# A change to a kernel

A Trainium2 kernel in Tile. Each change is traced through the code before it is run; then its result is given, and at the end why.

## The inputs

From the reference program:

~~~python
D_MODEL = 1024
BATCH = 1
SEQ = 1024
DEPTH = 4
N_MIXERS = 4
EPS = 1e-6
CONV_WIDTH = 1024
CONV_K = 3
FOX_HEADS = 8
FOX_HEAD_DIM = 128
FOX_WIDTH = FOX_HEADS * FOX_HEAD_DIM
Q_BLOCK = 128
GDN_HEADS = 8
GDN_HEAD_DIM = 128
GDN_WIDTH = GDN_HEADS * GDN_HEAD_DIM
GDN_CONV_K = 4
GDN_CHUNK = 64
SWA_HEADS = 16
SWA_KV_HEADS = 4
SWA_GROUP = SWA_HEADS // SWA_KV_HEADS
SWA_HEAD_DIM = 64
SWA_WIDTH = SWA_HEADS * SWA_HEAD_DIM
SWA_KV_WIDTH = SWA_KV_HEADS * SWA_HEAD_DIM
WINDOW = 128
ROPE_THETA = 10000.0
N_CONV_LAYERS = (DEPTH + 3) // 4
N_FOX_LAYERS = (DEPTH + 2) // 4
N_GDN_LAYERS = (DEPTH + 1) // 4
N_SWA_LAYERS = DEPTH // 4
kernel_name = "hybrid_interleaved_mixers"
_drawn_inputs = setup_inputs
def setup_inputs(seed: int = 0) -> dict:
    key = jax.random.key(seed)
    ks = jax.random.split(key, 24)
    f32 = jnp.float32
    D = D_MODEL
    def lin(k, shape):
        return jax.random.normal(k, shape, f32) * (shape[-2] ** -0.5)
    x = jax.random.normal(ks[0], (BATCH, SEQ, D), f32)
    offset = jax.random.randint(ks[1], (BATCH, 1), 0, 1024, dtype=jnp.int32)
    positions = offset + jnp.arange(SEQ, dtype=jnp.int32)[None, :]
    norm_w = 1.0 + 0.1 * jax.random.normal(ks[2], (DEPTH, D), f32)
    final_norm_w = 1.0 + 0.1 * jax.random.normal(ks[3], (D,), f32)
    conv_w_in = lin(ks[4], (N_CONV_LAYERS, D, 4 * CONV_WIDTH))
    conv_w_conv = jax.random.normal(ks[5], (N_CONV_LAYERS, CONV_K, CONV_WIDTH), f32) * (CONV_K ** -0.5)
    conv_w_out = lin(ks[6], (N_CONV_LAYERS, CONV_WIDTH, D))
    fox_w_in = lin(ks[7], (N_FOX_LAYERS, D, 4 * FOX_WIDTH + FOX_HEADS))
    fox_b_f = jax.random.uniform(ks[8], (N_FOX_LAYERS, FOX_HEADS), f32, 1.0, 5.0)
    fox_w_out = lin(ks[9], (N_FOX_LAYERS, FOX_WIDTH, D))
    gdn_w_in = lin(ks[10], (N_GDN_LAYERS, D, 4 * GDN_WIDTH + 2 * GDN_HEADS))
    gdn_w_conv = jax.random.normal(ks[11], (N_GDN_LAYERS, GDN_CONV_K, 3 * GDN_WIDTH), f32) * (GDN_CONV_K ** -0.5)
    gdn_a_log = jnp.log(jax.random.uniform(ks[12], (N_GDN_LAYERS, GDN_HEADS), f32, 1.0, 16.0))
    dt = jnp.exp(jax.random.uniform(ks[13], (N_GDN_LAYERS, GDN_HEADS), f32, math.log(1e-3), math.log(1e-1)))
    gdn_dt_bias = dt + jnp.log(-jnp.expm1(-dt))
    gdn_norm_w = 1.0 + 0.1 * jax.random.normal(ks[14], (N_GDN_LAYERS, GDN_HEAD_DIM), f32)
    gdn_w_out = lin(ks[15], (N_GDN_LAYERS, GDN_WIDTH, D))
    swa_w_in = lin(ks[16], (N_SWA_LAYERS, D, 2 * SWA_WIDTH + 2 * SWA_KV_WIDTH))
    swa_sinks = 0.5 * jax.random.normal(ks[17], (N_SWA_LAYERS, SWA_HEADS), f32)
    swa_w_out = lin(ks[18], (N_SWA_LAYERS, SWA_WIDTH, D))
    return {"x": x, "positions": positions, "norm_w": norm_w, "final_norm_w": final_norm_w,
            "conv_w_in": conv_w_in, "conv_w_conv": conv_w_conv, "conv_w_out": conv_w_out,
            "fox_w_in": fox_w_in, "fox_b_f": fox_b_f, "fox_w_out": fox_w_out,
            "gdn_w_in": gdn_w_in, "gdn_w_conv": gdn_w_conv, "gdn_a_log": gdn_a_log, "gdn_dt_bias": gdn_dt_bias,
            "gdn_norm_w": gdn_norm_w, "gdn_w_out": gdn_w_out,
            "swa_w_in": swa_w_in, "swa_sinks": swa_sinks, "swa_w_out": swa_w_out}
def setup_inputs(seed=0):
    import zlib
    import numpy as np
    out = dict(_drawn_inputs(seed))
    spreads = {}
    factors = {'swa_sinks': 22.402}
    for name, (base, spread) in spreads.items():
        noise = np.random.default_rng([zlib.crc32(name.encode()), seed]).standard_normal(out[name].shape)
        drawn = base * np.exp(spread * noise) if base else spread * noise
        out[name] = __import__('jax').numpy.asarray(drawn.astype(out[name].dtype))
    for name, factor in factors.items():
        out[name] = (out[name] * factor).astype(out[name].dtype)
    return out
~~~

## The kernel

This version passes the check below. Parts that the changes do not touch are left out, as marked.

~~~python
import itertools
import math
from contextlib import ExitStack
import numpy as np
import concourse.bass as bass
import concourse.tile as tile
from concourse import bass_utils, mybir
from concourse.masks import make_identity
from concourse._compat import with_exitstack
F32 = mybir.dt.float32
F32R = mybir.dt.float32r
I32 = mybir.dt.int32
# ... lines 13 to 17 left out
P = 128
D = 1024
S = 1024
NC_ = D // P
NH = 2
HT = S // NH
# ... lines 24 to 27 left out
def finish(steps):
    while True:
# ... lines 30 to 33 left out
class Core:
    def __init__(self, ctx, tc, a):
# ... lines 36 to 40 left out
        self.wp = ec(tc.tile_pool(name="wp", bufs=1))
        self.wk = ec(tc.tile_pool(name="wk", bufs=1))
# ... lines 43 to 45 left out
        self.hhi = [[self.act.tile([P, HT], F32R, name=f"hhi{c}_{h}") for h in range(NH)] for c in range(NC_)]
        self.hlo = [[self.act.tile([P, HT], F32R, name=f"hlo{c}_{h}") for h in range(NH)] for c in range(NC_)]
        self.Y = [[self.act.tile([P, HT], F32, name=f"y{c}_{h}") for h in range(NH)] for c in range(NC_)]
        self.xd = [[self.dram.tile([P, HT], F32, name=f"xd{c}_{h}") for h in range(NH)] for c in range(NC_)]
# ... lines 50 to 59 left out
    def params(self):
        nc, a = self.nc, self.a
        rows = [("norm_w", 4 * NC_), ("conv_w_conv", 3 * NC_), ("gdn_norm_w", 1), ("final_norm_w", NC_)]
        nr = sum(r for _, r in rows)
        prow = self.tmp("hf", 2)[:nr, :P]
        self.pcol, at = {}, 0
# ... lines 66 to 70 left out
        taps = self.tmp("hf", 2)[:96, :P]
# ... lines 72 to 87 left out
    def psum(self, tag, bufs=None):
        n = {"pj": 3, "tr": 2}.get(tag, 1) if bufs is None else bufs
        return self.ps.tile([P, 512], F32, name="ps_" + tag, tag=tag, bufs=n)
    def load_w(self, src, cols=P, eng=None):
        return [self.load_wk(src[j * 512:(j + 1) * 512, :], cols, eng) for j in range(2)]
    def load_wk(self, src, cols, eng=None):
        return self.split_w(self.raw_wk(src, cols), cols, eng)
    def raw_wk(self, src, cols):
        raw = self.wp.tile([P, 4, P], F32, name="wraw", bufs=3)
        self.nc.sync.dma_start(out=raw[:, :, :cols], in_=src.rearrange("(c p) n -> p c n", p=P))
        return raw
    def split_w(self, raw, cols, eng=None):
        nc = self.nc
        hi = self.wp.tile([P, 4, P], F32R, name="whi", bufs=WB)
        lo = self.wp.tile([P, 4, P], F32R, name="wlo", bufs=WB)
        nc.scalar.copy(hi[:, :, :cols], raw[:, :, :cols])
        (eng or nc.gpsimd).tensor_tensor(lo[:, :, :cols], raw[:, :, :cols], hi[:, :, :cols].bitcast(F32), op=ALU.subtract)
        return hi, lo
    def proj(self, w, half, m=P):
        return finish(self.proj_steps(w, half, m))
    def proj_steps(self, w, half, m=P, ps=None, cs=range(NC_)):
        nc = self.nc
        ps = self.psum("pj") if ps is None else ps
        for c in cs:
            hi, lo = w[c // 4]
            hi, lo = hi[:, c % 4, :m], lo[:, c % 4, :m]
            xhi, xlo = self.hhi[c][half], self.hlo[c][half]
            nc.tensor.matmul(ps[:m, :], hi, xhi, start=(c == 0), stop=False)
            nc.tensor.matmul(ps[:m, :], hi, xlo, start=False, stop=False)
            nc.tensor.matmul(ps[:m, :], lo, xhi, start=False, stop=(c == NC_ - 1))
            yield 64
        return ps
    def tmp(self, name, bufs=1):
        return self.wk.tile([P, HT], F32, name=name, tag=name, bufs=bufs)
    def gate2(self, w, c, half):
        finish(self.gate2_steps(w, c, half))
    def gate2_steps(self, w, c, half):
        nc = self.nc
        ps = yield from self.proj_steps(w, half)
# ... lines 127 to 137 stand in the diff
        nc.vector.tensor_scalar(ms[:, :n], ssq_ps, 1.0 / D, EPS, op0=ALU.mult, op1=ALU.add)
        rs = self.small.tile([P, 8], F32, name="rs")
        nc.gpsimd.tensor_tensor(rs[:, :n], ms[:, :n], self.mhalf[:, :n], op=ALU.pow)
        return rs
    def rms_rows(self, rs):
        nc = self.nc
        dg = self.tmp("acc").rearrange("p (b k) -> p b k", k=P)
        nc.vector.tensor_tensor(
            dg, self.ident[:, :].unsqueeze(1).broadcast_to([P, 4, P]),
            rs[:, 0:4].unsqueeze(2).broadcast_to([P, 4, P]), op=ALU.mult)
        rb = self.psum("tr")
        nc.tensor.matmul(rb, self.ones, dg[:, :, :], start=True, stop=True)
        return rb
    def norm_half(self, layer, half, rs):
# ... lines 152 to 158 stand in the diff
            eng = nc.gpsimd if c % 2 else nc.vector
            eng.tensor_tensor(self.hlo[c][half], hf, self.hhi[c][half].bitcast(F32), op=ALU.subtract)
    def start(self, layer, wsrc, st):
        nc = self.nc
        x = self.a["x"]
        E = mybir.EngineType
        scratch = itertools.cycle(("t", "cs", "sz"))
        xb, raws = [], []
        for b in range(8):
            xb.append(st.tile([P, D], F32, name="xb", bufs=8))
            n = 2 if b == 3 else 1
            for q in range(n):
                qs = slice(q * D // n, (q + 1) * D // n)
                nc.sync.dma_start(out=xb[b][:, qs], in_=x[0, b * P:(b + 1) * P, qs])
            if b == 3:
                prow = self.params()
            for i in {3: (0, 1, 2), 7: (3,)}.get(b, ()) if wsrc else ():
                raws.append(self.raw_wk(wsrc[i // 2][i % 2 * 512:(i % 2 + 1) * 512, :], P))
        self.pre = []
        ssqs, rss, pts = [], [], [{}, {}]
        def stats(half, b, qs, q):
            src = xb[half * 4 + b][:, qs]
            jk = st.tile([P, D], mybir.dt.bfloat16, name=f"jk{q}", bufs=1)[:, qs]
            ssq = ssqs[half][:, b, q:q + 1]
            if q:
                nc.vector.tensor_tensor_reduce(jk, src, src, 1.0, 0.0, ALU.mult, ALU.add, ssq)
            else:
# ... lines 186 to 197 left out
        with self.tc.manual_schedule(engines={E.PE, E.Activation, E.DVE}):
            for half in range(NH):
                ssqs.append(self.small.tile([P, 4, 2], F32, name="ssq"))
            for c, t in enumerate(("sc", "sc", "ov", "pj", "pj", "pj")):
# ... lines 202 to 217 left out
            for half in range(NH):
                lows = []
                for c in range(NC_ + 1):
                    if c < NC_:
                        hf = st.tile([P, HT], F32, name=next(scratch), bufs=2)
                        nc.vector.scalar_tensor_tensor(
                            hf, self.Y[c][half], self.col("norm_w", layer * NC_ + c), rb, op0=ALU.mult, op1=ALU.mult)
                        nc.scalar.copy(self.hhi[c][half], hf)
                        arrive(half, c + (2 if half else AHEAD))
                        lows.append((c, hf))
                    if c:
                        e, hf = lows.pop(0)
                        nc.vector.tensor_tensor(self.hlo[e][half], hf, self.hhi[e][half].bitcast(F32), op=ALU.subtract)
# ... lines 231 to 241 left out
    def residual(self, c):
        for half in range(NH):
            self.nc.sync.dma_start(out=self.xd[c][half], in_=self.Y[c][half])
    def out_half(self, half, wload, nxt, last):
        nc = self.nc
        acc = self.tmp("acc")
# ... lines 248 to 250 left out
        for fo in range(0 if half else 3):
            w = wload(fo)
            early.append((w, (yield from self.proj_steps(w, half, cs=range(NC_ - 1)))))
        if early:
            yield 0
        for fo in range(NC_):
            xr = self.tmp("xr", 2)
            nc.sync.dma_start(out=xr, in_=self.xd[fo][half])
            if early:
                w, ps = early.pop(0)
                ps = yield from self.proj_steps(w, half, ps=ps, cs=(NC_ - 1,))
            else:
                ps = yield from self.proj_steps(wload(fo), half)
            y = self.Y[fo][half]
            nc.vector.tensor_tensor(y, ps, xr, op=ALU.add)
            if not last:
                nc.sync.dma_start(out=self.xd[fo][half], in_=y)
            if fo == 0:
                nc.scalar.activation(acc, y, AF.Square)
            else:
                sq = self.tmp("hf", 2)
                nc.scalar.activation(sq, y, AF.Square)
                nc.vector.tensor_tensor(acc, acc, sq, op=ALU.add)
            if last:
                nc.scalar.mul(y, y, self.col("final_norm_w", fo))
            if last and fo == 4:
                for b in range(4):
                    ots[b] = self.fin.tile([P, D], F32, name="ot", bufs=8)
                    pt = self.out_rows(half, b, 0)
                    if b % 2:
# ... lines 281 to 287 stand in the diff
        rs = self.rstd_from(st[:, 0:4], 4)
        if not last:
            yield -4
            self.norm_half(nxt, half, rs)
            yield -3
            return
        pts = [self.out_rows(half, b, 1) for b in range(4)]
        for q in range(2):
            for b in range(4):
                t0 = half * HT + b * P
                r = rs[:, b:b + 1]
                o = ots[b][:, q * 512:(q + 1) * 512]
                src = pts[b] if q else o
                if b % 2:
                    nc.scalar.mul(o, src, r)
                else:
                    nc.vector.tensor_scalar(o, src, r, None, op0=ALU.mult)
                nc.sync.dma_start(out=out[0, t0:t0 + P, q * 512:(q + 1) * 512], in_=o)
    def out_rows(self, half, b, q):
        pt = self.psum("tr") if b % 2 else self.psum("sc", 2)
        for c in range(4):
            self.nc.tensor.transpose(pt[:, c * P:(c + 1) * P], self.Y[q * 4 + c][half][:, b * P:(b + 1) * P], self.ident)
        return pt
def layer_conv(k, out):
    nc = k.nc
    w_in = k.a["conv_w_in"][0]
    with k.tc.tile_pool(name="cv", bufs=2) as p:
        k.start(0, [w_in[:, j * 1024:j * 1024 + P] for j in (1, 2)], p)
        for f in range(NC_):
            names = ("c", "v", "b", "z")
            off = {"b": 0, "c": 1, "v": 2, "z": 3}
            w = {}
            for n in names:
                c0 = off[n] * 1024 + f * P
                w[n] = k.pre.pop(0) if k.pre else k.load_w(w_in[:, c0:c0 + P])
# ... lines 323 to 344 left out
            def one_z(h, t):
                ps = k.proj(w["z"], h)
                if f == NC_ - 1:
                    for c in range(f):
                        k.split_y(c, h)
# ... lines 350 to 368 left out
            else:
                for h in range(2):
                    one_b(h, t[h])
                    one_z(h, t[h])
                    k.split_y(f, h)
    yield
def layer_fox(k, out):
# ... lines 376 to 378 left out
    wload = lambda j, hd: k.load_w(w_in[:, j * 1024 + hd * P:j * 1024 + (hd + 1) * P])
    with k.tc.tile_pool(name="fx", bufs=1) as p:
        def keys(w, h):
            ps = yield from k.proj_steps(w, h)
            hi = p.tile([P, HT], F32R, name="khi", bufs=3)
            lo = p.tile([P, HT], F32R, name="klo", bufs=3)
            nc.scalar.copy(hi, ps)
            nc.vector.tensor_tensor(lo, ps, hi.bitcast(F32), op=ALU.subtract)
            return hi, lo
        def queries(w, h):
            ps = yield from k.proj_steps(w, h)
            hi = p.tile([P, HT], F32R, name="qhi", bufs=2)
            lo = p.tile([P, HT], F32R, name="qlo", bufs=2)
            nc.scalar.mul(hi, ps, -sc)
            nc.vector.scalar_tensor_tensor(lo, ps, -sc, hi.bitcast(F32), op0=ALU.mult, op1=ALU.subtract)
            return hi, lo
        def wvalues(hd):
            w = []
            c0 = 2048 + hd * P
            for j in range(4):
                rows = w_in[j * 256:(j + 1) * 256, :].rearrange("(c p) n -> p c n", p=P)
                if hd:
                    raw = k.wp.tile([P, 2, 256], F32, name="wraw", bufs=3)
                    hi = k.wp.tile([P, 2, 256], F32R, name="whi", bufs=WB)
# ... lines 403 to 411 left out
                nc.gpsimd.tensor_tensor(lo, raw, hi.bitcast(F32), op=ALU.subtract)
                w.append((hi, lo))
            return w
        def values(w, b, fl):
# ... lines 416 to 418 left out
            for c in range(NC_):
                xhi, xlo = k.hhi[c][b // 4][:, tok], k.hlo[c][b // 4][:, tok]
# ... lines 421 to 427 left out
            nc.vector.scalar_tensor_tensor(lo, ps[:, 0:256], 0.5, hi.bitcast(F32), op0=ALU.mult, op1=ALU.subtract)
# ... lines 429 to 431 left out
        wk_, wq = wload(1, 0), wload(0, 0)
        ks0 = [(yield from keys(wk_, 0))]
        qs0 = [(yield from queries(wq, 0))]
# ... lines 435 to 443 left out
        def gates():
# ... lines 445 to 448 left out
            nc.vector.scalar_tensor_tensor(fl, fl, 0.0, ab, op0=ALU.min, op1=ALU.subtract)
# ... lines 450 to 461 left out
        for hd in range(8):
            if hd == 0:
                ks, qs = ks0, qs0
                wv = wvalues(0)
                ks.append(finish(keys(wk_, 1)))
                qs.append(finish(queries(wq, 1)))
                vs = [values(wv, b, fl) for b in range(8)]
                gates()
            else:
                wk_, wq = wload(1, hd), wload(0, hd)
                ks = [finish(keys(wk_, h)) for h in range(NH)]
                qs = [finish(queries(wq, h)) for h in range(NH)]
# ... lines 474 to 481 left out
            wz = wload(3, hd)
            for h in range(NH):
                k.gate2(wz, hd, h)
                if hd == 7:
                    for c in range(7):
                        k.split_y(c, h)
            for j in range(4):
# ... lines 489 to 493 left out
                for kk in range(j + 1):
# ... lines 495 to 510 left out
                    nc.vector.tensor_tensor(lo[:, :at], pt[:, :at], hi[:, :at].bitcast(F32), op=ALU.subtract)
# ... lines 512 to 520 left out
                if hd == 7 and j % 2 == 1:
                    k.split_y(7, j // 2)
def fox_probs(k, p, i, qs, ks, c_b, c_m):
# ... lines 524 to 553 left out
    for t, (lg, w) in enumerate(out):
# ... lines 555 to 560 left out
    return [lg for lg, _ in out]
def rope_tables(k, p):
    nc = k.nc
    tabs = [[k.dram.tile([P, HT], F32, name=f"tab{j}_{h}") for h in range(NH)] for j in range(2)]
# ... lines 565 to 571 left out
    for h in range(NH):
# ... lines 573 to 592 left out
def layer_swa(k, out):
    nc = k.nc
    w_in = k.a["swa_w_in"][0]
    with k.tc.tile_pool(name="sw", bufs=1) as p:
        tab = [[p.tile([P, HT], F32, name=f"rt{j}_{h}") for h in range(NH)] for j in range(2)]
        for h in range(NH):
# ... lines 599 to 609 left out
        def rope(w, h, scale):
            ps = yield from k.proj_steps(w, h)
            a = p.tile([P, HT], F32, name="ra", bufs=2)
            if scale == 1.0:
                nc.scalar.copy(a, ps)
            else:
                nc.scalar.mul(a, ps, scale)
            b = p.tile([P, HT], F32, name="rb", bufs=1)
            for d0, s0 in ((0, 32), (32, 0), (64, 96), (96, 64)):
                nc.sync.dma_start(out=b[d0:d0 + 32, :], in_=a[s0:s0 + 32, :])
            nc.gpsimd.tensor_tensor(a, a, tab[0][h], op=ALU.mult)
            nc.vector.tensor_tensor(b, b, tab[1][h], op=ALU.mult)
            nc.vector.tensor_tensor(a, a, b, op=ALU.add)
            return a
        vv = [p.tile([P, 4, P], F32R, name=f"vv{b}") for b in range(8)]
        def values(half):
            for b in range(4 * half, 4 * half + 4):
                ps = k.psum("pj")[:, :256]
                tok = slice((b % 4) * P, (b % 4 + 1) * P)
                for c in range(NC_):
                    xhi, xlo = k.hhi[c][half][:, tok], k.hlo[c][half][:, tok]
                    hi, lo = wv[c // 2][0][:, c % 2, :], wv[c // 2][1][:, c % 2, :]
                    nc.tensor.matmul(ps, xhi, hi, start=(c == 0), stop=False)
                    nc.tensor.matmul(ps, xhi, lo, start=False, stop=False)
                    nc.tensor.matmul(ps, xlo, hi, start=False, stop=(c == NC_ - 1))
                pv4 = ps.rearrange("p (v d) -> p v d", d=64)
                nc.scalar.mul(vv[b][:, :, 0:64], pv4, 0.5)
                nc.vector.scalar_tensor_tensor(vv[b][:, :, 64:128], pv4, 0.5, vv[b][:, :, 0:64].bitcast(F32),
                                               op0=ALU.mult, op1=ALU.subtract)
# ... lines 639 to 645 stand in the diff
                src = slice(u * 64, u * 64 + 64)
                for o in range(2):
                    eng = nc.scalar.copy if o else nc.vector.tensor_copy
                    eng(kh[u][o * 64:o * 64 + 64, :], a[src, :])
                nc.vector.tensor_tensor(kl[src, :], a[src, :], kh[u][src, :].bitcast(F32), op=ALU.subtract)
            kk[m, h] = kh, kl
        def queries(w, g, h):
            odd = g // 2 % 2
            a = yield from rope(w, h, -0.125)
            pair = []
            for u in range(2):
                q = p.tile([P, HT], F32R, name="qst", bufs=4)
                src = slice(u * 64, u * 64 + 64)
                hs = slice(odd * 64, odd * 64 + 64)
                ls = slice(64 - odd * 64, 128 - odd * 64)
                nc.scalar.copy(q[hs, :], a[src, :])
                if u == odd:
                    hsrc = q[hs, :]
                else:
                    hr = p.tile([P, HT], F32R, name="hr", bufs=1)
                    nc.vector.tensor_copy(hr[src, :], a[src, :])
                    hsrc = hr[src, :]
                nc.vector.tensor_tensor(q[ls, :], a[src, :], hsrc.bitcast(F32), op=ALU.subtract)
                pair.append(q)
            qs[g, h] = pair
        wload = lambda c0: k.load_w(w_in[:, c0:c0 + P])
# ... lines 672 to 688 stand in the diff
        wq = {0: wload(0)}
        for h in range(NH):
            yield from keys(wk_, h)
            split_keys(0, h)
            yield from queries(wq[0], 0, h)
        wv = []
        for j in range(4):
            raw = k.wp.tile([P, 2, 256], F32, name="wraw", bufs=3)
            nc.sync.dma_start(out=raw, in_=w_in[j * 256:(j + 1) * 256, 1280:1536].rearrange("(c p) n -> p c n", p=P))
            hi = k.wp.tile([P, 2, 256], F32R, name="whi", bufs=WB)
            lo = k.wp.tile([P, 2, 256], F32R, name="wlo", bufs=WB)
            nc.scalar.copy(hi, raw)
            nc.gpsimd.tensor_tensor(lo, raw, hi.bitcast(F32), op=ALU.subtract)
            wv.append((hi, lo))
        for h in range(NH):
            values(h)
        wz[0] = wload(1536)
        finish(k.gate2_steps(wz[0], 0, 0))
        wq[1] = wload(P)
        with k.tc.manual_schedule(engines={mybir.EngineType.PE}):
            blks = {}
            def stage(n):
                if n in blks and next(blks[n], None) == "end":
                    del blks[n]
            def slot(fill, units):
                bud[0] += units
                while bud[0] > 0:
                    if fill is out and held[0]:
                        bud[0] = 0
                        return
                    c = next(fill, None)
                    if not c:
                        held[0], bud[0] = c == 0, 0
                        return c is None
                    bud[0] -= c
            bud, held = [0], [False]
            for n in range(64 + 4):
                g, i = n // 8, n % 8
                if i == 0 and g < 8:
                    if n:
                        finish(fill)
                    fill, bud[0] = window(g), 0
                if n == 64:
                    for c in range(7):
                        k.split_y(c, 1)
                if n < 64:
# ... lines 735 to 743 stand in the diff
                            k.split_y(7, 0)
                            held[0] = False
# ... lines 746 to 753 stand in the diff
                        slot(out, 64)
        k.split_y(7, 1)
def swa_block(k, p, g, i, q, kk, vv, sk, band):
    nc = k.nc
    kv = g // 2
    hs = slice((kv % 2) * 64, (kv % 2) * 64 + 64)
    qsl = slice((i % 4) * P, (i % 4 + 1) * P)
    kbs = [i - 1, i] if i else [0]
    n = len(kbs) * P
    ps = k.psum("sc", 2).rearrange("p (u n) -> p u n", u=2)
    lg = p.tile([P, HT], F32, name="lg", bufs=3).rearrange("p (u n) -> p u n", u=2)
    st = k.small.tile([P, 4, 2], F32, name="st", bufs=6)
    runs = []
    for kb in kbs:
        if runs and runs[-1][0] == kb // 4:
            runs[-1][2] += P
        else:
            runs.append([kb // 4, (kb % 4) * P, P])
    for u in range(2):
        at = 0
        for h, k0, w in runs:
            kh, kl = kk[g // 4, h]
            nc.tensor.matmul(ps[:, u, at:at + w], q[u][:, qsl], kh[kv % 2][:, k0:k0 + w], start=True, stop=False)
            nc.tensor.matmul(ps[:, u, at:at + w], q[u][hs, qsl], kl[hs, k0:k0 + w], start=False, stop=True)
            at += w
    for u in range(2):
# ... lines 780 to 798 left out
    nc.vector.tensor_tensor(lo[:, :2 * n], pt[:, :2 * n], hi[:, :2 * n].bitcast(F32), op=ALU.subtract)
    yield
    ov = k.psum("ov")
    for j, kb in enumerate(kbs):
# ... lines 803 to 814 left out
class Gdn:
    def __init__(self, k, p):
# ... lines 817 to 819 left out
        dt = lambda nm: [[k.dram.tile([P, HT], F32, name=f"{nm}{hd}_{h}") for h in range(NH)] for hd in range(8)]
        self.kT_d, self.kd_d, self.E_d = dt("gkT"), dt("gkd"), dt("gE")
        self.LT_d = [[k.dram.tile([4 * 129, P], F32, name=f"gLT{hd}_{h}") for h in range(NH)] for hd in range(8)]
        self.T_d = [[k.dram.tile([P, 32 * 32], F32, name=f"gT{b}_{t}") for t in range(2)] for b in range(2)]
# ... lines 824 to 826 left out
    def gate_setup(self):
# ... lines 828 to 839 left out
        self.br_d = [[k.dram.tile([1, HT], F32, name=f"gbr{hd}_{h}") for h in range(NH)] for hd in range(8)]
# ... lines 841 to 843 left out
    def gates(self):
# ... lines 845 to 847 left out
        for h in range(NH):
            ps = yield from k.proj_steps(self.wg, h, 16)
# ... lines 850 to 856 left out
        tmp = p.tile([P, 8, 8, 8], F32, name="qT", bufs=2)
        x, e, wt, q, eg = (tmp[:, i] for i in range(5))
# ... lines 859 to 867 left out
        nc.vector.scalar_tensor_tensor(wt, wt, -1.0, e, op0=ALU.add, op1=ALU.subtract)
# ... lines 869 to 871 left out
        nc.vector.tensor_tensor(x, x, e, op=ALU.subtract)
# ... lines 873 to 878 left out
        G = tmp[:, 5]
# ... lines 880 to 883 left out
        nc.vector.tensor_tensor(flat(cols[:, 3]), ps[:, 64:128], flat(G), op=ALU.subtract)
# ... lines 885 to 887 left out
        for i, src in enumerate((G, eg)):
            nc.tensor.transpose(ps[0:64, 128 + i * P:128 + (i + 1) * P], flat(src), k.ident)
        for i, dst in enumerate((self.g_d, self.eg_d)):
# ... lines 891 to 900 left out
    def conv_steps(self, w, grp, h, name, bufs, cut=False):
        k, p, nc = self.k, self.p, self.nc
        ps = yield from k.proj_steps(w, h)
# ... lines 904 to 914 left out
        for j, eng in ((2, nc.vector), (1, nc.vector), (0, nc.vector)):
            eng.scalar_tensor_tensor(u, cb[:, j:j + HT], tap(j), u, op0=ALU.mult, op1=ALU.add)
# ... lines 917 to 952 left out
    def keys(self, hd, h, w):
        k, p, nc = self.k, self.p, self.nc
        b4 = lambda t: t.rearrange("p (c d) -> p c d", d=P)
        kr = yield from self.conv_steps(w, 8 + hd, h, "kT", NB, cut=True)
        yield
        nc.sync.dma_start(out=self.kT_d[hd][h], in_=kr)
        yield
        pt = self.to_tokens(kr)
        rk = self.sumsq(pt, "rk")
        nc.vector.tensor_scalar(rk, rk, EPS, None, op0=ALU.add)
        nc.gpsimd.tensor_tensor(rk, rk, k.mhalf[:, 0:4], op=ALU.pow)
        kq = p.tile([P, 4, 4], F32, name="kq", bufs=3)
        nc.vector.tensor_tensor(kq, self.cols[:, :, hd, h * 4:(h + 1) * 4],
                                rk.unsqueeze(1).broadcast_to([P, 4, 4]), op=ALU.mult)
        yield
        kd = p.tile([P, 4, P], F32, name="vb", bufs=2)
        for c in range(4):
            nc.scalar.mul(kd[:, c, :], pt[:, c, :], kq[:, 3, c:c + 1])
        nc.sync.dma_start(out=self.kd_d[hd][h], in_=kd)
        nc.gpsimd.tensor_copy(self.kg[:, hd * 2 + h, :], kq[:, 2, :])
        E = self.E.pop((hd, h))
        nc.gpsimd.tensor_tensor(b4(E), b4(E), rk.unsqueeze(2).broadcast_to([P, 4, P]), op=ALU.mult)
        nc.sync.dma_start(out=self.E_d[hd][h], in_=E)
        yield
        pb = k.psum("ov")
        nc.tensor.transpose(pb[0:4, 0:P], kq[:, 0, :], k.ident)
        row = p.tile([P, P], F32, name="sn", bufs=3)[0:4]
        nc.scalar.copy(row, pb[0:4, 0:P])
        nc.sync.dma_start(out=self.br_d[hd][h].rearrange("o (c t) -> (o c) t", t=P), in_=row)
        yield
        br = p.tile([P, HT], F32, name="qT", bufs=2)
        nc.sync.dma_start(out=br, in_=self.br_d[hd][h].broadcast_to([P, HT]))
        yield
        nc.gpsimd.tensor_tensor(br, br, E, op=ALU.mult)
        yield
        pa = k.psum("sc", 2)
        for c in range(4):
            cs = slice(c * P, (c + 1) * P)
            nc.tensor.matmul(pa[:, cs], kr[:, cs], kr[:, cs], start=True, stop=True)
        LT = p.tile([P, HT], F32, name="LT", bufs=3)
        nc.vector.tensor_tensor(LT, pa, br, op=ALU.mult)
        nc.sync.dma_start(out=self.chunks(self.LT_d[hd][h]), in_=LT.rearrange("p (c i) -> p c i", i=P))
        yield
        self.blocks(hd, h)
        yield
# ... lines 998 to 1002 left out
        at = (hd % 4) * 32 + h * 16
# ... lines 1004 to 1028 left out
    def advance(self, b, n):
        if b not in self.sol:
            self.sol[b] = self.solve(b, self.U)
        for _ in range(n):
# ... lines 1033 to 1086 left out
    def wload(self, j, hd):
        if hd < 8:
            self.w[j] = self.k.load_w(self.w_in[:, j * 1024 + hd * P:j * 1024 + (hd + 1) * P])
    def prepare(self, hd, h):
        k, p, nc = self.k, self.p, self.nc
        hs = slice(h * HT, (h + 1) * HT)
        LT, TT, T1, kT = self.ahead.pop(0)
# ... lines 1094 to 1098 left out
        def mixed(steps, vals, every):
            n = 0
            while True:
# ... lines 1102 to 1106 left out
                if n == vals:
                    yield from self.values()
                if every and n % every == 0:
                    yield from itertools.islice(mg, 1)
        first = hd == 0
        q = yield from mixed(self.conv_steps(self.w[0], hd, h, "qT", 2), LAG, 0 if first else 2)
        if h:
            self.wload(0, hd + 1)
        if not first:
            yield from mg
        v = yield from mixed(self.conv_steps(self.w[2], 16 + hd, h, "cv", 2), 0, 2)
        yield from mg
        if h:
            self.wload(2, hd + 1)
# ... lines 1121 to 1138 left out
        for v, hd, h in self.vals:
            vb = self.p.tile([P, 4, P], F32, name="vb", bufs=2)
            self.nc.vector.tensor_tensor(vb, self.to_tokens(v), self.colb(0, hd, h), op=ALU.mult)
            self.prep[hd, h].append(vb)
            yield 43
        self.vals = []
    def kd_load(self, n):
        if n < 64:
            kd = self.p.tile([P, P], F32, name="kd", bufs=3)
            self.nc.sync.dma_start(out=kd, in_=self.kd_d[n // 8][n // 4 % 2][:, (n % 4) * P:(n % 4 + 1) * P])
            self.kds.append(kd)
    def scan(self, hd, h):
        k, p, nc = self.k, self.p, self.nc
        kT, TT, qd, sq, QK, vb = self.prep.pop((hd, h))
        st = self.st if h else None
        so = p.tile([P, 4], F32, name="so", bufs=2)
        late = []
        for c in range(4):
            cs = slice(c * P, (c + 1) * P)
            n = h * 4 + c
            self.kd_load(hd * 8 + n + 2)
            kd = self.kds.pop(0)
            ps = k.psum("sc", 2)
            if st is None:
                r = vb[:, c, :]
            else:
                nc.tensor.matmul(ps[:, 0:P], kT[:, cs], st, start=True, stop=True)
# ... lines 1166 to 1178 stand in the diff
                sn = p.tile([P, P], F32, name="sn", bufs=3)
                if st is None:
                    ins = nc.vector.tensor_copy(sn, ps[:, 2 * P:3 * P])
                else:
                    ins = nc.vector.scalar_tensor_tensor(sn, st, self.egl[:, hd, n:n + 1],
                                                         ps[:, 2 * P:3 * P], op0=ALU.mult, op1=ALU.add)
                with k.tc.issue_after(ins.ins):
                    self.advance(1, 1)
            late.append((c, st, vn))
            if c == 0:
                if self.tail:
                    yield from self.tail()
                ov = k.psum("ov")
            else:
                for e, s0, v0 in late:
                    es = slice(e * P, (e + 1) * P)
                    if s0 is not None:
                        nc.tensor.matmul(ov[:, es], qd[:, es], s0, start=True, stop=False)
                    nc.tensor.matmul(ov[:, es], QK[:, es], v0, start=(s0 is None), stop=True)
                for e, _, _ in late:
                    es = slice(e * P, (e + 1) * P)
                    jk = p.tile([P, P], F32, name="jk", bufs=1)
# ... lines 1201 to 1207 stand in the diff
        os_ = p.tile([P, 4, P], F32, name="os", bufs=1)
        nc.vector.tensor_tensor(os_, ov.rearrange("p (c d) -> p c d", d=P), so.unsqueeze(2).broadcast_to([P, 4, P]),
                                op=ALU.mult)
        def tail():
            pt = self.to_tokens(os_.rearrange("p c d -> p (c d)"))
            y = k.Y[hd][h]
            nc.vector.scalar_tensor_tensor(y, pt.rearrange("p c d -> p (c d)"), self.won, y, op0=ALU.mult, op1=ALU.mult)
            if hd == 7:
                k.split_y(7, h)
            yield
        self.tail = tail
FILL = 1300
# ... lines 1220 to 1225 stand in the diff
        g.E = {}
        g.prep, g.kds, g.ahead, g.w, g.vals, g.tail, g.sol = {}, [], [], {}, [], None, {}
        run = lambda it: [None for _ in it]
        zs = {}
        none = iter(())
        def zraw(c, j):
            raw = p.tile([P, 4, P], F32, name="LT", bufs=3) if j else p.tile([P, 4, P], F32, name="os")
            k.nc.sync.dma_start(out=raw, in_=g.w_in[j * 512:(j + 1) * 512, 3 * 1024 + c * P:3 * 1024 + (c + 1) * P]
                                .rearrange("(c p) n -> p c n", p=P))
            return raw
        def zsplit(c, raw):
            hi = p.tile([P, 4, P], F32R, name="cv", bufs=2)
            lo = p.tile([P, 4, P], F32R, name="QK", bufs=2)
            k.nc.scalar.copy(hi, raw)
            k.nc.gpsimd.tensor_tensor(lo, raw, hi.bitcast(F32), op=ALU.subtract)
            zs.setdefault(c, []).append((hi, lo))
        raws = []
        def gate(c, h):
            load = h and c < 7
            if load:
                raws.append(zraw(c + 1, 1))
            for i, u in enumerate(k.gate2_steps(zs[c], c, h)):
                if i == 0 and not h and 0 < c < 7:
                    raws.append(zraw(c + 1, 0))
                if load and i % 4 == 3:
                    zsplit(c + 1, raws.pop(0))
                yield u
        for c in range(2):
            zs[c] = k.load_w(g.w_in[:, 3 * 1024 + c * P:3 * 1024 + (c + 1) * P])
        yield from gate(0, 0)
        half = gate(1, 0)
        for _ in range(2):
# ... lines 1258 to 1260 left out
        def take(it, n=1):
            for _ in range(n):
# ... lines 1263 to 1266 left out
        with k.tc.manual_schedule(engines={E_.PE}):
            other = k.gate2_steps(zs[0], 0, 1)
            for _ in range(8):
# ... lines 1270 to 1275 left out
            zfill = itertools.chain(gate(1, 1), *(gate(c, h) for c in range(2, 8) for h in range(NH)))
            g.wload(1, 0)
            fill = itertools.chain(*(g.prepare(i // 2, i % 2) for i in range(16)),
                                   itertools.islice(out, 6), g.values(), out)
            stages[0] = g.keys(0, 0, g.w[1])
# ... lines 1281 to 1290 left out
            def step(n):
                hd, h = n // 2, n % 2
                dec = decs.pop(0)
                if n < 16:
                    cur = stages[n] = g.keys(hd, h, g.w[1])
# ... lines 1296 to 1299 left out
                if n < 15 and h:
                    wraw = kraw.pop(0)
# ... lines 1302 to 1320 left out
                if n < 16:
                    take(cur)
                decs.append(g.decay((n + 1) // 2, (n + 1) % 2) if n < 15 else none)
                take(decs[0])
                stage(n - 2)
                stage(n - 1)
                if 10 <= n < 16:
                    g.advance(0, 3)
                if n == 14:
                    g.wload(0, 0)
                if n == 15:
                    g.wload(2, 0)
            decs = [g.decay(0, 1)]
            take(decs[0])
            kraw = [[k.raw_wk(g.w_in[j * 512:(j + 1) * 512, 1024 + P:1024 + 2 * P], P) for j in range(2)]]
            with k.tc.manual_schedule(engines={E_.Activation, E_.Pool}):
                for n in range(1, 16):
                    step(n)
            g.ahead.append(g.loads(0, 0))
            for j in range(2):
                g.kd_load(j)
            step(16)
            step(17)
            stage(15)
            take(zfill, 30)
            g.advance(1, 24)
            done = 0
# ... lines 1348 to 1362 stand in the diff
            for c in range(7):
                k.split_y(c, 1)
    yield
W_OUT = {0: "conv_w_out", 1: "fox_w_out", 2: "gdn_w_out", 3: "swa_w_out"}
LAYERS = {0: layer_conv, 1: layer_fox, 2: layer_gdn, 3: layer_swa}
@with_exitstack
def hybrid(ctx, tc, layers, *aps):
    a = dict(zip(_INS + ["rope_cols", "out"], aps))
    k = Core(ctx, tc, a)
    if layers[0] != 0:
        with tc.tile_pool(name="st", bufs=1) as p:
            k.start(layers[0], None, p)
            for c in range(NC_):
                k.residual(c)
    if 3 in layers and 0 not in layers:
        with tc.tile_pool(name="rt", bufs=1) as p:
            rope_tables(k, p)
    outs, body = [], []
    for i, l in enumerate(layers):
        last = i == len(layers) - 1
        wload = lambda fo, l=l: k.load_w(a[W_OUT[l]][0, :, fo * P:(fo + 1) * P])
        outs.append([k.out_half(half, wload, None if last else layers[i + 1], last) for half in range(NH)])
        body.append(LAYERS[l](k, outs[i][0]))
    for i, (first, second) in enumerate(outs):
        finish(body[i])
        if i == len(layers) - 1:
            k.fin = ctx.enter_context(tc.tile_pool(name="fin", bufs=1))
            body.append(iter(()))
        with tc.manual_schedule(engines={mybir.EngineType.PE}):
            for steps, other in ((first, second), (second, body[i + 1])):
                for c in steps:
                    for _ in range(-c):
# ... lines 1395 to 1401 left out
    half = 32
# ... lines 1403 to 1405 left out
def kernel(**inputs):
    import concourse.bacc as _bacc
    from concourse.bass_utils import run_bass_kernel_spmd as _run
# ... lines 1409 to 1417 left out
    for i, (shape, dtype) in enumerate(_OUTS):
# ... lines 1419 to 1423 left out
~~~

## The check

Each version is built for the chip and then run in the instruction-level simulator with its race detector on. The run must end, and the outputs must be finite and agree with the reference within bounds. A version can fail by a data race, a semaphore race, a deadlock, NaN or inf, wrong values, a read of memory that it has not written, or a refusal by the build. The simulator fills memory that was never written with NaN and refuses most reads of bytes that still belong to an earlier tile. Tile gives a tile its slot at its first write; tiles of one tag take their slots in the order in which the code first writes them, while other ready work may be reordered; a deadlock over slots is found when the kernel is built.

## Change 1, to the kernel above

~~~diff
--- before.py
+++ after.py
@@ -127,11 +127,11 @@
         y = self.Y[c][half]
         nc.scalar.activation(y, ps, AF.Tanh, scale=0.5)
         nc.vector.scalar_tensor_tensor(y, y, 1.0, ps, op0=ALU.add, op1=ALU.mult)
-    def split_y(self, c, half):
+    def split_y(self, c, half, eng=None):
         nc = self.nc
         y = self.Y[c][half]
         nc.scalar.copy(self.hhi[c][half], y)
-        nc.vector.tensor_tensor(self.hlo[c][half], y, self.hhi[c][half].bitcast(F32), op=ALU.subtract)
+        (eng or nc.vector).tensor_tensor(self.hlo[c][half], y, self.hhi[c][half].bitcast(F32), op=ALU.subtract)
     def rstd_from(self, ssq_ps, n):
         nc = self.nc
         ms = self.small.tile([P, 8], F32, name="ms")
@@ -152,7 +152,7 @@
         nc = self.nc
         rb = self.rms_rows(rs)
         for c in range(NC_):
-            hf = self.tmp("hf", 2)
+            hf = self.tmp("xr" if c % 2 else "hf", 2)
             nc.vector.scalar_tensor_tensor(
                 hf, self.Y[c][half], self.col("norm_w", layer * NC_ + c), rb, op0=ALU.mult, op1=ALU.mult)
             nc.scalar.copy(self.hhi[c][half], hf)
@@ -281,7 +281,7 @@
                         nc.scalar.copy(ots[b][:, 0:512], pt)
                     else:
                         nc.vector.tensor_copy(ots[b][:, 0:512], pt)
-        yield -3
+        yield -4
         st = self.psum("ov")
         for b in range(4):
             nc.tensor.matmul(st[:, b:b + 1], acc[:, b * P:(b + 1) * P], self.ones[:, 0:1], start=True, stop=True)
@@ -639,7 +639,7 @@
         def keys(w, h):
             ka[h] = yield from rope(w, h, 1.0)
         def split_keys(m, h):
-            a = ka[h]
+            a = ka.pop(h)
             kh = [p.tile([P, HT], F32R, name=f"kh{v}_{h}") for v in range(2)]
             kl = p.tile([P, HT], F32R, name=f"kl_{h}")
             for u in range(2):
@@ -672,17 +672,24 @@
         ka, kk, qs, wz = {}, {}, {}, {}
         def window(g):
             n = g + 1
+            if n == 7:
+                wz[n] = wload(1536 + n * P)
+                yield from k.gate2_steps(wz[n], n, 0)
+                yield from queries(wq[n], n, 0)
+                yield from k.gate2_steps(wz[g], g, 1)
+                yield from queries(wq[n], n, 1)
+                return
             yield from k.gate2_steps(wz[g], g, 1)
             if n == 8:
                 return
             yield from queries(wq[n], n, 0)
-            if n < 7:
-                wq[n + 1] = wload((n + 1) * P)
+            wq[n + 1] = wload((n + 1) * P)
+            if n % 4 == 0:
+                wk_ = wload(1024 + n // 4 * P)
+                yield from keys(wk_, 0)
             yield from queries(wq[n], n, 1)
             if n % 4 == 0:
-                wk_ = wload(1024 + n // 4 * P)
-                for h in range(NH):
-                    yield from keys(wk_, h)
+                yield from keys(wk_, 1)
             wz[n] = wload(1536 + n * P)
             yield from k.gate2_steps(wz[n], n, 0)
         wk_ = wload(1024)
@@ -735,9 +742,10 @@
                     blks[n] = swa_block(k, p, g, i, qs[g, i // 4], kk, vv, sk, band)
                 for s in range(3):
                     stage(n - (0, 2, 3)[s])
-                    if n == 31 and s == 0:
-                        for h in range(NH):
-                            split_keys(1, h)
+                    if n in KS and s == 0:
+                        split_keys(1, KS.index(n))
+                    if SY <= n < SY + 7 and s == SS:
+                        k.split_y(n - SY, 0, SE(nc))
                     if s == 2:
                         stage(n - 4)
                         if n == 63:
@@ -746,8 +754,6 @@
                     if g < 7:
                         slot(fill, 2 * 64 if g == 3 else 4 * 64 // 3)
                     elif g == 7:
-                        if n * 3 + s < 56 * 3 + 7:
-                            k.split_y(n * 3 + s - 56 * 3, 0)
                         if slot(fill, 85):
                             fill = out
                     elif n < 66:
@@ -1166,13 +1172,13 @@
                 r = p.tile([P, P], F32, name="r", bufs=2)
                 nc.vector.scalar_tensor_tensor(r, ps[:, 0:P], self.kg[:, hd * 2 + h, c:c + 1], vb[:, c, :],
                                                op0=ALU.mult, op1=ALU.add)
-            yield
+            yield W1
             nc.tensor.matmul(ps[:, P:2 * P], TT[:, c, :], r, start=True, stop=True)
             vn = p.tile([P, P], F32, name="vn", bufs=3)
             ins = nc.vector.tensor_copy(vn, ps[:, P:2 * P])
             with k.tc.issue_after(ins.ins):
                 self.advance(1, 1)
-            yield
+            yield W2
             sn = None
             if n < 7:
                 nc.tensor.matmul(ps[:, 2 * P:3 * P], kd, vn, start=True, stop=True)
@@ -1201,7 +1207,7 @@
                     nc.scalar.activation(jk, ov[:, es], AF.Square, accum_out=so[:, e:e + 1])
                 late = []
             st = sn
-            yield
+            yield W3
         self.st = st
         nc.vector.scalar_tensor_tensor(so, so, 1.0 / 128.0, sq, op0=ALU.mult, op1=ALU.add)
         nc.gpsimd.tensor_tensor(so, so, k.mhalf[:, 0:4], op=ALU.pow)
@@ -1220,6 +1226,9 @@
 HOPS = 13
 ZF = 5
 LAG = 5
+SY, SS, SE = 52, 1, lambda nc: nc.gpsimd
+KS = (30, 32)
+W1, W2, W3 = 25, 0, -25
 def layer_gdn(k, out):
     with k.tc.tile_pool(name="gd", bufs=1) as p:
         g = Gdn(k, p)
@@ -1348,15 +1357,16 @@
             for i in range(16):
                 while len(g.prep.get((i // 2, i % 2), ())) < 6:
                     next(fill)
-                for j, _ in enumerate(g.scan(i // 2, i % 2)):
+                for j, extra in enumerate(g.scan(i // 2, i % 2)):
                     if i == 14 and j < 7:
                         k.split_y(j, 0)
-                    while done < FILL // HOPS:
+                    quota = FILL // HOPS + (extra or 0)
+                    while done < quota:
                         c = next(fill)
                         done += c
                         if c == 0:
                             assert i == 15 and j > 3
-                    done -= FILL // HOPS
+                    done -= quota
             for _ in range(3):
                 next(out)
             run(g.tail())
~~~

### Trace

1. The hunks, in order.
 - `split_y` gains `eng`, which picks the engine that writes `hlo[c][half]`.
 - `norm_half` takes its scratch from tag "xr" for odd c and "hf" for even c (both `[P, HT]` F32, 2 slots).
 - `out_half` yields -4 where it yielded -3 before the `st` matmuls.
 - `split_keys` pops `ka[h]`.
 - `window` has a new order for n == 7, and for n == 4 keys 0 now comes before queries 1.
 - The main loop calls `split_keys(1, 0)` at n=30 and `split_keys(1, 1)` at n=32. `split_y(0..6, 0)` moves to n=52..58, s=1, on GpSimd; the old calls at n=56..58 go.
 - `scan` yields 25, 0, -25, and the driver adds them to its quota.
 - New constants appear at module level.

2. GpSimd operands in `split_y`. `y`, `hhi` and `hlo` come from `self.act`, and `norm_half` already lets GpSimd write `hlo` from `hhi`. None is PSUM, which the Trainium skill's PSUM page forbids to GpSimd. Legal.

3. "xr" in `norm_half`. `out_half` for half 1 takes an xr tile before its projection and reads it after. Can that tile block four new xr tiles? With -4 and -4, the second generator has taken eight steps when `norm_half` runs. A `proj_steps` call is eight yields, so step 8 has issued all of the fo=0 matmuls; the add that frees xr needs only `ps` and xr. Nothing in it needs the norm, so both slots come free. Closed.

4. -4 instead of -3 and the "acc" tag, `bufs=1`. If the second half's `acc` were first written before `dg` in `rms_rows`, `dg` would wait for a tile last read at the end of that half. The write `nc.scalar.activation(acc, y, AF.Square)` follows `ps = yield from self.proj_steps...`, so it needs a ninth `next`. For half 1 `range(0 if half else 3)` gives no early steps. Eight steps stop exactly before it, and the later `yield -3` follows `norm_half`. Closed, by one step. With the next layer as `other`, eight steps stay in its first half-0 projection (`keys(wk_, 0)`, or `gate(0, 0)` in gdn), so nothing there reads `hhi[.][1]` before `norm_half(nxt, 1)` rewrites it. In the printed slots of swa and gdn, `out` is stopped near its `yield 0`, far from -4.

5. `ka.pop(h)`: is the key there? Layer start: `keys` then `split_keys(0, h)`, present. Window(3), n=24..31, at 128 units a slot: order is gate2(3,1), queries(4,0), keys 0, queries(4,1), keys 1, gate2(4,0), eight yields of 64 each. `ka[0]` is set on call 25. Before n=30, s=0 there are 18 slots, 36 yields. Present. `ka[1]` is set on call 41; at n=32 `finish(fill)` has run. Present.

6. Old kh/kl tiles. `kk[0, 0]` is last read by block 28 (kbs 3, 4), whose score matmuls are in its first stage at n=28, before 30. `kk[0, 1]` is last read by block 31, staged before n=32. New readers: block 32 stages before `split_keys(1, 1)`, but has kbs=[0] and needs only `kk[1, 0]`. Block 36 is the first to read `kk[1, 1]`. Closed.

7. "ra" has 2 slots. Order: queries(4,0) A, keys 0 B, queries(4,1) A, keys 1 next. Does keys 1 wait on B, read only by the later split? Forty yields are used after 20 slots, that is after n=30, s=1; call 41, with the ra write, falls in the slot of s=2. `split_keys(1, 0)` was written at s=0 of n=30, and its kh slots wait only for block 28. B is free. The next ra after keys 1 is in window(4) after gate2(4,1), past n=32. "qst" (4 slots): queries(4,1) waits for block 31's score matmul, which needs none of these tiles. Closed.

8. Weight slots. In window(3), wq[4], wq[5] and wk_ must be live together: keys 0 needs wk_ on the ordered PE before queries(4,1) releases wq[4]. That is six tiles of whi and six of wlo. Window(6) likewise holds wq[7], wz[6] and wz[7], six. `WB` is on a line left out. With six or more and slots from a free pool, wz[3]'s and wq[6]'s slots serve; with fewer the PE would stall for ever. The printed lines leave this open and show no failure.

9. `split_y` at n=52 overwrites `hhi[0][0]` while window(6) runs. Does that window still read half 0? Order: gate2(7,0) and queries(7,0) on half 0, then gate2(6,1) and queries(7,1) on half 1. `4*64//3` is 85. At n=52, s=1, before its slot, 13 slots have run: 1105 units, 18 yields. Half 0 needs 16. All half-0 matmuls are issued before the overwrite, and Tile orders the write after them. Had gate2(6,1) stayed second, that would not hold; the reorder closes it.

10. Is Y ready? `split_y(6, 0)` at n=58 needs blocks 48..51; block 51's last stage runs at n=55. c=0 to 5 are older by more. `gate2` of Y[7][0] is not in this range. Does `out` read too early? Window(7) is 512 units: six slots give 510 and eight yields; the seventh, n=58, s=0, ends it and sets `fill = out`. The first `out` step is in the slot of n=58, s=1, after `split_y(6, 0)` in the same iteration. Early projections stop at c=6; c=7 is behind `held` until n=63. Closed exactly.

11. The n == 7 branch loads no wq[8], as before. `qs[7, 0]` and `qs[7, 1]` are set by `finish(fill)` at n=56. queries(7,0) needs qst slots read by blocks 48..51; its writes lie off the PE, and those blocks do not depend on them. Closed.

12. gdn quotas. 1300 // 13 = 100; a chunk spends 125 + 100 + 75 = 300, as before; the tail's None counts 100. In scan 15, j=0..3 give 125, 225, 325, 400; old 100, 200, 300, 400. Since j=3 ends at 400 in both, the zero of `out` arrives no earlier than j>3, and `split_y(7, 0)` in the j=2 tail precedes it. In scan 14 the summed quota runs at most 25 units ahead within a chunk. Where that could meet an `out` step depends on the left-out part of `prepare`; the `split_y(j, 0)` calls run over the first seven of 13 hops, before each quota.

13. Forecast. No printed line gives a failure. The riskiest new access is the overwrite of `hhi[0][0]` at n=52, closed by 18 yields against 16. The `acc` order closes by one step. What remains open is `WB`, where too few slots would be a deadlock at build. A pass is the likelier result.

Verdict before the run: it passes the check (chance of passing: 80 in 100).

### Result

The version passed the check.

## Why change 1 passed

A near version deadlocked:

~~~text
DeadlockException: Deadlock detected!
Tile whi_3245 (needed by I-3247, InstTensorCopy from kernel.py::103) is waiting for a slot of tag 'whi' (without tag= or offset=, a tile's tag is its name) of pool 'wp' (bufs=6); all of that tag's slots are held by whi_3077, whi_3083, whi_3157, whi_3163, whi_3201, whi_3207.
Tile acc_3091 (needed by I-3092, InstTensorTensor from kernel.py::145) is waiting for a slot of tag 'acc' (without tag= or offset=, a tile's tag is its name) of pool 'wk' (bufs=1); all of that tag's slots are held by acc_3021.
[cut]
~~~

From that version to this one (the hunks that bear on the fault; 7 others are left out):

~~~diff
--- before.py
+++ after.py
@@ -288,5 +288,5 @@
         rs = self.rstd_from(st[:, 0:4], 4)
         if not last:
-            yield -5
+            yield -4
             self.norm_half(nxt, half, rs)
             yield -3
~~~

The tightest place is the one-slot tag "acc". The second half's generator must not write its `acc` before `rms_rows` writes `dg`, which also takes `self.tmp("acc")`. It runs one step for each unit of the negative yields ahead of `self.norm_half(nxt, half, rs)`. This version yields -4 and -4, which is eight steps. `proj_steps` yields eight times and half 1 has no early projection, so `nc.scalar.activation(acc, y, AF.Square)` falls in the ninth step. `dg` therefore comes first.

The near version differs there by `yield -5`: 4 + 5 is nine steps. Its message fits. `acc_3091`, needed by an InstTensorTensor (likely the write of `dg`), waits for the only slot, held by `acc_3021`, likely the second half's sum. That sum is freed only after its `st` matmuls, which stand behind the `rb` matmul on the ordered PE, and `rb` needs `dg`. The wait for `whi_3245` likely follows, as the six held weight tiles feed matmuls queued behind the stall.

The rule that tiles of one tag take slots in the order of first writes comes from the check. The yield counts come from the code. The starting kernel ran 3 + 4, or seven steps.

On a chip. No chip run of this version is shown, and a pass in the simulator leaves that open.

The trace in hindsight. Step 4 decided it: "Eight steps stop exactly before it". The near version's nine steps and its `acc` wait confirm that margin of one.

No conclusion of a step is found false. Step 9 does misstate the old order: it says "stayed second", but the old window ran gate2(6,1) first. With it first, half 0 needs 32 yields, and with it second 24, so either is more than 18. The recounts hold: 18 yields against 16 at n=52, 36 yields before n=30, and 400 units by j=3 in scan 15.

Step 8 rested on the left-out `WB`. The message prints 'wp' (bufs=6) for `whi`, so the six tiles counted there fit exactly, and the pass settles that doubt. Step 12 left open the part of `prepare` that is not printed; the pass settles only that it did no harm in the simulator.

Step 13 ranked the overwrite of `hhi[0][0]` above the `acc` order. No run shown tests that overwrite with the old window order (not run).

To carry over. When a change alters how many steps one generator runs ahead inside another, count the yields up to its next first write of a tag with a single slot, and check that the other user of that tag writes first.
